# A change to a kernel

A Trainium2 kernel in raw Bass for eight cores. Each change is traced through the code before it is run; then its result is given, and at the end why.

## The inputs

From the reference program:

~~~python
D_MODEL = 1024
BATCH = 8
SEQ = 2048
DEPTH = 1
DEC_BATCH = 128
DEC_SEQ = 8
PAST_LEN = 16384
PAGE_SIZE = 128
D_CONV = D_MODEL
CONV_WIDTH = 3
POOL_WINDOWS = (2, 4, 8, 16)
N_POOL_GROUPS = len(POOL_WINDOWS)
D_POOL = D_MODEL
POOL_GROUP = D_POOL // N_POOL_GROUPS
POOL_BUF = max(POOL_WINDOWS) - 1
D_FF = 4 * D_MODEL
D_IN_ALL = 3 * D_CONV + D_POOL + 2 * D_MODEL
EPS = 1e-6
kernel_name = "gated_conv_pool_hybrid_step"
def setup_inputs(seed: int = 0) -> dict:
    key = jax.random.key(seed)
    ks = jax.random.split(key, 16)
    n = jax.random.normal
    f32 = jnp.float32
    return {
        "x_prompt": n(ks[0], (BATCH, SEQ, D_MODEL), f32),
        "x_sample": n(ks[1], (DEC_BATCH, DEC_SEQ, D_MODEL), f32),
        "state_conv": n(ks[2], (DEPTH, DEC_BATCH, CONV_WIDTH - 1, D_CONV), f32),
        "state_pool": n(ks[3], (DEPTH, DEC_BATCH, POOL_BUF, D_POOL), f32),
        "g_pre_mix": 1.0 + 0.05 * n(ks[4], (DEPTH, D_MODEL), f32),
        "w_in": n(ks[5], (DEPTH, D_MODEL, D_IN_ALL), f32) * D_MODEL ** -0.5,
        "b_gate": 0.1 * n(ks[6], (DEPTH, 2 * D_MODEL), f32),
        "w_conv": n(ks[7], (DEPTH, CONV_WIDTH, D_CONV), f32) * CONV_WIDTH ** -0.5,
        "w_out_conv": n(ks[8], (DEPTH, D_CONV, D_MODEL), f32) * D_CONV ** -0.5,
        "w_pool_group": n(ks[9], (DEPTH, N_POOL_GROUPS, POOL_GROUP, POOL_GROUP), f32) * POOL_GROUP ** -0.5,
        "pool_scale": 1.0 + 0.05 * n(ks[10], (DEPTH, D_POOL), f32),
        "w_o": n(ks[11], (DEPTH, D_MODEL, D_MODEL), f32) * D_MODEL ** -0.5,
        "g_post_mix": 1.0 + 0.05 * n(ks[12], (DEPTH, D_MODEL), f32),
        "g_pre_mlp": 1.0 + 0.05 * n(ks[13], (DEPTH, D_MODEL), f32),
        "w_up": n(ks[14], (DEPTH, D_MODEL, D_FF), f32) * D_MODEL ** -0.5,
        "w_down": n(ks[15], (DEPTH, D_FF, D_MODEL), f32) * D_FF ** -0.5,
        "g_post_mlp": 1.0 + 0.05 * n(jax.random.fold_in(key, 99), (DEPTH, D_MODEL), f32),
    }
~~~

## The kernel

This version passes the check below. Parts that the changes do not touch are left out, as marked.

~~~python
import numpy as np
from contextlib import ExitStack
import concourse.bass as bass
import concourse.mybir as mybir
from concourse.bass_utils import run_bass_kernel_spmd
F32 = mybir.dt.float32
BF16 = mybir.dt.bfloat16
ALU = mybir.AluOpType
AF = mybir.ActivationFunctionType
SZ = {F32: 4, BF16: 2}
D = 1024
KC = 8
# ... lines 13 to 25 left out
O_SPT = O_T + 24832
O_M = O_SPT + 7680
O_S = O_M + 18432
AR_BYTES = 210112
NCH = 33
O_W = 138432
LOW = 8
O_WPG = O_W + NCH * 2048
SLOT = {}
# ... lines 35 to 48 left out
def mix_no(m, tg):
    return 2 * m + tg if tg < 2 else 16 + 3 * m + (tg - 2)
def tile_group(i):
    return i // 4
def program_order():
# ... lines 54 to 71 left out
    s.append(("xtr", 0))
# ... lines 73 to 75 left out
    s.append(("xtr", 1))
    s.append(("cbanks", ((0, 0),)))
    tiles(0, 0)
    s.append(("xtr", 2))
    tiles(0, 1)
    tiles(1, 0)
    s.append(("xnorm", 3))
    tiles(1, 1)
    tiles(0, 2)
    tiles(1, 2)
    s.append(("xtr", 3))
    tiles(2, 0, 1, 2)
    s.append(("cmm", 0, 0, 384, 512, (0, 1, 2)))
    s.append(("xnorm", 4))
    s.append(("cew_a", 0, 0))
    s.append(("cbanks", ((1, 0),)))
    s.append(("cmm", 1, 0, 0, 512, (0,)))
    s.append(("xtr", 4))
    s.append(("cmm", 1, 0, 0, 512, (1, 2)))
    s.append(("cew_b", 0, 0))
    s.append(("xnorm", 5))
    s.append(("xnorm", 6))
    s.append(("cbanks", ((0, 1),)))
    s.append(("cmm", 0, 1, 0, 128, (0, 1, 2)))
    s.append(("xtr", 5))
# ... lines 101 to 106 stand in the diff
    s.append(("cmm", 0, 1, 256, 384, (0, 1, 2)))
    s.append(("xtr", 7))
    s.append(("cmm", 0, 1, 384, 512, (0, 1, 2)))
    weights(*[("a", 0, j, c) for j in range(4, 8) for c in range(3)])
    s.append(("wpg",))
    s.append(("cew_a", 1, 0))
    s.append(("cew_b", 1, 0))
    s.append(("cew_a", 0, 1))
    s.append(("cew_b", 0, 1))
    def conv(j, tg):
        s.append(("cbanks", ((j, tg),)))
        s.append(("cmm", j, tg, 0, TGS[tg][1], (0, 1, 2)))
        s.append(("cew_a", j, tg))
        s.append(("cew_b", j, tg))
    conv(1, 1)
    weights(("u", 0, 0), ("m", 0, 0))
    conv(2, 0)
    conv(2, 1)
    ahead = {0: [("u", 0, 1)], 2: [("m", 0, 1)], 4: [("m", 0, 2), ("u", 0, 2)], 6: [("m", 0, 3)], 8: [("m", 0, 4)]}
    for n, (j, tg) in enumerate((j, tg) for j in range(3, 8) for tg in (0, 1)):
        weights(*ahead.get(n, ()))
        if n < 9:
            s.append(("xnorm", 8 + n))
# ... lines 130 to 143 stand in the diff
    ahead = {(1, 0): [("m", 0, 5)], (2, 0): [("m", 0, 6), ("m", 0, 7)], (3, 0): [("a", 1, 0)],
             (4, 0): [("a", 1, 1), ("a", 1, 2)], (5, 0): [("a", 1, 3)], (6, 0): [("a", 1, 4)], (7, 0): [("o", 0)]}
    for m in range(8):
        for tg in HTG[0]:
            weights(*ahead.get((m, tg), ()))
# ... lines 149 to 154 stand in the diff
        for tg in HTG[1]:
            weights(*ahead.get((j, tg), ()))
            conv(j, tg)
            if tg == 2 and j > 0:
                s.append(("second", j - 1))
            elif tg == 3:
                s.append(("mixout", j))
                s.append(("first", j))
    weights(("u", 1, 2))
    for j in range(2):
        for tg in HTG[1]:
            s.append(("u", j, tg))
            if (j, tg) == (0, 3):
                s.append(("second", 7))
    ahead = {(0, 2): [("m", 1, 3)], (1, 2): [("m", 1, 4)], (2, 2): [("u", 1, 3), ("m", 1, 5)], (3, 2): [("m", 1, 6)],
             (4, 2): [("m", 1, 7)]}
    for m in range(8):
        for tg in HTG[1]:
            weights(*ahead.get((m, tg), ()))
            if (m, tg) == (6, 2):
                s.append(("upload", 0, 0))
            s.append(("m", m, tg))
            if m < 6:
                s.append(("u", m + 2, tg))
            if (m, tg) == (5, 4):
                s.append(("states",))
                for t in (8, 9, 10, 11, 12, 16):
                    s.append(("xr", t))
# ... lines 183 to 186 left out
    for n, i in enumerate(range(8, NT)):
        if n == 1:
            s.append(("upload", 0, 1))
        if n == 0:
            for t in (13, 14, 15):
                s.append(("xr", t))
# ... lines 193 to 286 left out
        self.wait = {}
# ... lines 288 to 290 left out
    def take(self, key, after, hold=False):
# ... lines 292 to 307 left out
def plan_banks(order):
    B = Banks()
    for u in order:
        kind, a = u[0], u[1:]
# ... lines 312 to 314 left out
        elif kind == "xtr":
            B.take(("xtr", a[0]), (("evT", a[0]),))
            B.end(("xtr", a[0]))
# ... lines 318 to 326 left out
        elif kind == "m":
            for c, end in enumerate(("sig", "sig", "mA", "mB")):
                B.take(("m",) + a + (c,), ((end, mix_no(*a), c) if c < 2 else (end, mix_no(*a)),))
# ... lines 330 to 384 left out
def prod(xs):
    r = 1
    for x in xs:
        r *= int(x)
    return r
class Events:
# ... lines 391 to 401 left out
    def tick(self, engine, *event):
        return self.up(engine + "_done", 1, event)
    def land(self, buffer, *event):
        return self.up("dma_" + buffer, 16, event)
    def at(self, *event):
        name, value = self.known[event] if self.known is not None else ("pe_done", 1)
        return self.sem(name), value
# ... lines 409 to 412 left out
    def wait_ge(self, sem, value):
        if self.seen.get(sem.name, 0) < value:
            self.seen[sem.name] = value
            self.eng.wait_ge(sem, value)
def view(t, boff, dt, shape):
    n = prod(shape)
    e0 = boff // 2
    ap = t[:, e0:e0 + n * SZ[dt] // 2]
    if dt != BF16:
        ap = ap.bitcast(dt)
    if len(shape) == 2:
        ap = ap.rearrange("p (a b) -> p a b", b=shape[1])
    elif len(shape) == 3:
        ap = ap.rearrange("p (a b c) -> p a b c", b=shape[1], c=shape[2])
    return ap
def write_program(nc, known):
    def din(name, shape):
        return nc.dram_tensor(name, list(shape), F32, kind="ExternalInput").ap()
    def dout(name, shape):
        return nc.dram_tensor(name, list(shape), F32, kind="ExternalOutput").ap()
    x_p = din("x_p", [NP, D])
    x_s = din("x_s", [128, D])
# ... lines 435 to 440 stand in the diff
    w_a = din("w_a", [8, 128, 3, 1024])
    w_u = din("w_u", [4, 128, 2, 1024])
    w_m = din("w_m", [8, 128, 3, 1024])
    w_pg = din("w_pg", [128, 2048])
    w_o = din("w_o", [2, 128, 4096])
    w_up3 = din("w_up3", [8, 128, 3072])
    w_up1 = din("w_up1", [8, 128, 1024])
    w_dn = din("w_dn", [4, 4, 128, 2048])
    y_p = dout("y_p", [NP, D])
    y_s = dout("y_s", [128, D])
    ncp = dout("ncp", [128, KC * 2])
    npp = dout("npp", [128, KC * 15])
    ncs = dout("ncs", [128, KC * 32])
    nps = dout("nps", [128, KC * 240])
    x1_d = nc.dram_tensor("x1_d", [NT, 128, D], F32, kind="Internal").ap()
    def x_rows(i):
        return x_p[i * 128:(i + 1) * 128, :] if i < 16 else x_s[:, :]
    def y_rows(i):
        return y_p[i * 128:(i + 1) * 128, :] if i < 16 else y_s[:, :]
    def to_all(v):
        return bass.AP(v.tensor, 0, [[0, 128], [1, D]])
    stack = ExitStack()
    with stack:
# ... lines 464 to 473 left out
        EV = Events(nc, stack, known)
        at, tick, land = EV.at, EV.tick, EV.land
        ORDER = program_order()
        BANK = plan_banks(ORDER)
        def arv(off, dt, shape):
            return view(AR, off, dt, shape)
# ... lines 480 to 484 left out
        def h_tile(i):
            h = 0 if i < 8 else 1
            l = i * 128 - HBASE[h]
            return HH[h][:, :, l:l + 128]
        ApT = arv(O_A, BF16, [KC, 1152])
        mgT = arv(O_M, BF16, [KC, 1152])
# ... lines 491 to 493 left out
            return CS[:, col:col + n]
        stat_col = {}
        def stat(*key):
            if key not in stat_col:
                stat_col[key] = len(stat_col) % NSTAT
            return STAT[:, stat_col[key]:stat_col[key] + 1]
        for u in ORDER:
            if u[0] == "xnorm":
                stat("x", u[1])
            elif u[0] == "first":
                stat("mix", u[1])
            elif u[0] == "second":
                stat("x1", u[1])
            elif u[0] == "d3" and u[1] == 1:
                stat("y", 16)
            elif u[0] == "d5":
                for i in range(4):
                    stat("y", 8 * u[1] + i)
                    stat("r", u[1], i)
            elif u[0] == "d6":
                for i in range(4):
                    stat("l", u[1], i)
        def bank(*key):
# ... lines 517 to 529 stand in the diff
        USX = [arv(O_T + 14528 + i * 1472, F32, [16, 23]) for i in range(2)]
        TMPC = arv(O_T + 17472, F32, [16])
        PB = arv(O_T + 17536, F32, [527])
        QB = arv(O_T + 19648, F32, [527])
        PSX = arv(O_T + 21760, F32, [16, 23])
        QSX = arv(O_T + 23232, F32, [16, 23])
        SPT = arv(O_SPT, F32, [KC, 240])
        IDF = arv(O_T + 9504, F32, [128])
        o = O_S + 5376
        GPM = arv(o + 16384, F32, [D])
        GPL = arv(o + 20480, F32, [D])
        XR = [[o + i * 4096 for i in range(3)],
# ... lines 542 to 547 stand in the diff
            return arv(MT[i // 8 if i < 16 else 1][i % 2], dt, [D])
        def hn_slot(i):
            return i % 5 if i < 8 else i % 4
        def hn(i):
            return arv(HN[0 if i < 8 else 1][hn_slot(i)], BF16, [D])
        def conv_w(h, j, c):
            off = SLOT[("a", 0, j, c)] if h == 0 else SLOT[("a", 1, j)] + c
            return arv(O_W + off * 2048, BF16, [KC, 128])
        def w_chunk(key, c):
            return arv(O_W + (SLOT[key] + c) * 2048, BF16, [KC, 128])
        def w_out(nh):
            return arv(O_W + SLOT[("o", nh)] * 2048, BF16, [KC, 512])
        def w_rows(key):
            if key[0] == "a":
                return (w_a[key[2]][:, key[3]:key[3] + 1, :], 1) if key[1] == 0 else (w_a[key[2]], 3)
            if key[0] == "u":
                return w_u[key[2]], 2
            if key[0] == "m":
                return w_m[key[2]], 3
            return w_o[key[1]], 4
        W0, W1, W2, W3 = (144576 + i * 16384 for i in range(4))
        O_Y = 100352
        LAY = [
# ... lines 571 to 581 left out
        GPO = arv(0, F32, [D])
        XL = (4096, 8192, 12288, 43008, 47104, 75776, 79872, 38912,
              8192, 43008, 47104, 75776, 79872, 34816, 38912, 67584, 4096)
        SMT = arv(12288, F32, [D])
        SA = arv(133120, BF16, [32, 128])
        JUNK = arv(141312, BF16, [D])
# ... lines 588 to 607 left out
        def y_at(u, n=1):
            return arv(O_Y + u * 1024, BF16, [n * 512])
        def xl_at(i):
            return arv(XL[i], F32, [D])
        def t1v(half, i, side=None):
            off = LAY[half]["t1"][i]
            return arv(off, F32, [D]) if side is None else arv(off + side * 2048, F32, [512])
        def cr2v(half, i):
            return arv(LAY[half]["cr2"][i], F32, [512])
        def cl2v(half, i):
            return arv(LAY[half]["cl2"][i], F32, [512])
        def z_buffer(j, tg):
            return ZX if (half_of(tg), j) == (0, 2) else Z[j % 2]
        u_prompt = [u[1:] for u in ORDER if u[0] == "u" and TGS[u[2]][2] == "p"]
        u_place = {ju: n for n, ju in enumerate(u_prompt)}
        def uc_buffer(j, tg):
            return UC[u_place[j, tg] % 3]
        def tensor_program(e):
            w = Waiter(e)
            def bank_free(*key):
                for event in BANK.wait[key]:
                    w.wait_ge(*at(*event))
# ... lines 630 to 636 stand in the diff
                    w.wait_ge(*at("w", ("a", 0, j, c) if h == 0 else ("a", 1, j)))
                    wt = conv_w(h, j, c)
                    for k in range(KC):
                        mm = e.matmul(bank("conv", j, tg, c)[:, lo:hi], wt[:, k, :], hk(k, c0 + lo, c0 + hi),
                                      start=(k == 0), stop=(k == KC - 1))
                    mm.then_inc(*tick("pe", "conv", conv_no(j, tg), c))
            def pool_product(j, tg):
                h, (c0, n, kind) = half_of(tg), TGS[tg]
                bank_free("u", j, tg)
                w.wait_ge(*at("w", ("u", h, j // 2)))
                wt = w_chunk(("u", h, j // 2), j % 2)
                for k in range(KC):
                    mm = e.matmul(bank("u", j, tg)[:, 0:n], wt[:, k, :], hk(k, c0, c0 + n),
                                  start=(k == 0), stop=(k == KC - 1))
                mm.then_inc(*tick("pe", "u", j, tg))
            def mix_products(m, tg):
                h, (c0, n, kind) = half_of(tg), TGS[tg]
                l0, g = c0 - HBASE[half_of(tg)], m // 2
                q = mix_no(m, tg)
                w.wait_ge(*at("w", ("m", h, m)))
                for b, c in ((0, 1), (1, 2)):
                    bank_free("m", m, tg, b)
# ... lines 659 to 674 left out
                mm.then_inc(*tick("pe", "Bp", q))
            def out_product(i):
                l = i * 128 - HBASE[0 if i < 8 else 1]
                w.wait_ge(*at("merge", mix_no(7, tile_group(i))))
# ... lines 679 to 861 left out
            for u in ORDER:
# ... lines 863 to 869 left out
                elif kind == "xtr":
                    turned = bank("xtr", a[0]).bitcast(BF16)
                    bank_free("xtr", a[0])
                    w.wait_ge(*at("xn", a[0]))
                    for k in range(KC):
                        tr = e.transpose(turned[:, k * 128:(k + 1) * 128],
                                         XN[a[0] % 3][:, k * 128:(k + 1) * 128], IDB[:, :])
# ... lines 877 to 905 left out
        def scalar_program(e):
            w = Waiter(e)
            def square_sum(junk, x, ss, *event):
                e.activation(junk, x, AF.Square, accum_out=ss).then_inc(*tick("act", "sq", *event))
                w.wait_ge(*at("sq", *event))
                e.activation(ss, ss, AF.Sqrt, bias=cs(C_EPS), scale=1.0 / D).then_inc(*tick("act", "root", *event))
            def conv(j, tg, part):
# ... lines 913 to 932 left out
                if part == "a":
                    if tg == 2 and j == 0:
                        w.wait_ge(*at("merge", mix_no(7, 1)))
# ... lines 936 to 979 left out
            def gates(m, tg):
                n, q = TGS[tg][1], mix_no(m, tg)
# ... lines 982 to 1026 left out
                    e.activation(ubuf(half, "t", n), bank("b", half, n),
                                 AF.Relu).then_inc(*tick("act", "c21", half, n))
            def up_c12(half, b):
                for f in range(2):
                    n = 2 * b + f
                    x = ubuf(half, "c", n)
                    w.wait_ge(*at("c12", half, n))
                    e.activation(x, x, AF.Relu).then_inc(*tick("act", "rl", half, n))
                    w.wait_ge(*at("rl", half, n))
                    if (half, n) == (0, 4):
                        w.wait_ge(*at("x1_out", 13))
                    elif (half, n) == (0, 8):
                        w.wait_ge(*at("x1_out", 11))
                        w.wait_ge(*at("x1_out", 12))
                    elif (half, n) == (0, 13):
                        w.wait_ge(*at("turned", 13))
                        w.wait_ge(*at("turned", 16))
                    e.activation(act_at(n, 2), x, AF.Square).then_inc(*tick("act", "rq2", half, n))
            e.dma_start(out=CS[:, 0:64], in_=consts).then_inc(*land("const", "const"))
            for u in ORDER:
                kind, a = u[0], u[1:]
                if kind == "setup":
                    w.wait_ge(*at("eps"))
# ... lines 1050 to 1059 stand in the diff
                    pool(*a)
                elif kind == "m":
                    gates(*a)
                elif kind == "first":
                    i = a[0]
                    if i == 8:
                        w.wait_ge(*at("merge", mix_no(7, 3)))
                    if i > 1:
                        w.wait_ge(*at("x1", i - 2))
                    w.wait_ge(*at("mix", i, 1))
                    square_sum(mt(i, BF16), pair("o", i), stat("mix", i), "mix", i)
                elif kind == "second":
                    i = a[0]
                    turns = 5 if i < 8 else 4
                    if i - turns >= (0 if i < 8 else 8):
                        w.wait_ge(*at("turned", i - turns))
                    w.wait_ge(*at("x1", i))
                    if i == 8:
                        w.wait_ge(*at("nps_out"))
                    square_sum(hn(i), xr(i), stat("x1", i), "x1", i)
                elif kind == "new":
                    up_new(*a)
                elif kind == "fin" and a[2] == 2:
# ... lines 1083 to 1109 left out
                elif kind == "d3":
# ... lines 1111 to 1118 left out
                    if half == 1:
# ... lines 1120 to 1122 left out
                        square_sum(JUNK, SMT, stat("y", 16), "y", 16)
                elif kind == "d5":
                    half = a[0]
                    for i in range(4):
# ... lines 1127 to 1130 left out
                        square_sum(JUNK, t1v(half, i), stat("y", t), "y", t)
                        w.wait_ge(*at("C22", half, i))
                        e.activation(JUNK[:, HF[0]], cr2v(half, i), AF.Square,
                                     accum_out=stat("r", half, i)).then_inc(*tick("act", "sq_r", half, i))
                elif kind == "d6":
                    half = a[0]
                    for i in range(4):
                        s1 = stat("l", half, i)
# ... lines 1139 to 1144 left out
                        e.activation(s1, s1, AF.Sqrt, bias=stat("r", half, i),
                                     scale=1.0 / D).then_inc(*tick("act", "root_l", half, i))
            w.wait_ge(*at("yl", 15, 1))
            e.dma_start(out=y_rows(15)[:, HF[1]], in_=cr2v(1, 3)).then_inc(*land("yl1_last", "out_r", 15))
        def vector_program(e):
            w = Waiter(e)
            def reciprocal(ss, root, *event):
                w.wait_ge(*at(root, *event))
                e.reciprocal(ss, ss).then_inc(*tick("dve", "rstd", *event))
                w.wait_ge(*at("rstd", *event))
            def conv(j, tg, part):
# ... lines 1156 to 1175 left out
                if part == "a":
                    w.wait_ge(*at("conv", no, 1))
                    w.wait_ge(*at("xv", no))
                    e.tensor_tensor(z(2, 2 + nn), flat(bank("conv", j, tg, 1)), flat(xv),
                                    ALU.mult).then_inc(*tick("dve", "z", no))
# ... lines 1181 to 1184 left out
                e.scalar_tensor_tensor(flat(tcv), z(1, 1 + nn), cs(C_WC + 8 + j), flat(tcv), ALU.mult,
                                       ALU.add).then_inc(*tick("dve", "cv1", no))
                w.wait_ge(*at("cv1", no))
                e.scalar_tensor_tensor(flat(tcv), z(2, 2 + nn), cs(C_WC + 16 + j), flat(tcv), ALU.mult,
# ... lines 1189 to 1191 left out
                e.tensor_tensor(out, flat(bank("conv", j, tg, 2)), flat(tcv),
                                ALU.mult).then_inc(*tick("dve", "Ap", no))
            def pool(j, tg):
# ... lines 1195 to 1220 left out
                else:
# ... lines 1222 to 1238 left out
                    e.scalar_tensor_tensor(out, sl(uc, 15, end), -float(win), sl(total, 15, end), ALU.mult,
                                           ALU.add).then_inc(*tick("dve", *done))
                if tg == 0:
# ... lines 1242 to 1244 left out
                    else:
                        nf = win - 1
                        w.wait_ge(*at("late"))
                        e.tensor_tensor(TMPC[:, 0:nf], total[:, 15:15 + nf], FAC[:, g, 0:nf],
                                        ALU.mult).then_inc(*tick("dve", "first_sums", j))
                        w.wait_ge(*at("first_sums", j))
                        e.scalar_tensor_tensor(plT[:, pj, 0:nf], uc[:, 15:15 + nf], -float(win), TMPC[:, 0:nf],
                                               ALU.mult, ALU.add).then_inc(*tick("dve", "pooled", j, tg))
            def merge(m, tg):
                h, (c0, n, kind), q = half_of(tg), TGS[tg], mix_no(m, tg)
# ... lines 1255 to 1258 left out
                e.tensor_tensor(s1, bank("m", m, tg, 2)[:, 0:n], s1, ALU.mult).then_inc(*tick("dve", "mA", q))
                w.wait_ge(*at("late"))
                w.wait_ge(*at("Bp", q))
                w.wait_ge(*at("sig", q, 1))
                e.scalar_tensor_tensor(s2, bank("m", m, tg, 3)[:, 0:n], cs(C_PS + m), s2, ALU.mult,
                                       ALU.mult).then_inc(*tick("dve", "mB", q))
# ... lines 1265 to 1306 left out
            def relu_square(x, n, half, q):
                e.scalar_tensor_tensor(act_at(n, q), x, 0.0, x, ALU.max, ALU.mult).then_inc(
# ... lines 1309 to 1335 left out
                             (("dn", half, 3, pc), ("D5", half, 3), ("b0", half, pc)), pc)
            def sums_b1(half):
                for pc in range(4):
                    after = (("dn", half, 3, pc),) if half == 0 else (("dn", 1, 3, pc), ("smp2", 3))
                    down_sum("b1", half, 1, 3, 1, after + (("b0", half, pc),), pc)
            def sums_b2(half):
                for pc in range(4):
                    down_sum("b2", half, 2, 2, 0, (("b0b", half, pc), ("D2", half, 3)), pc)
            def out_scale(x, t):
                ss = stat("y", t)
                reciprocal(ss, "root", "y", t)
                w.wait_ge(*at("gpo"))
                e.scalar_tensor_tensor(x, x, ss, GPO, ALU.mult, ALU.mult).then_inc(*tick("dve", "mlpn", t))
            for u in ORDER:
                kind, a = u[0], u[1:]
                if kind == "setup":
                    e.memset(cs(C_EPS), EPS).then_inc(*tick("dve", "eps"))
                    w.wait_ge(*at("ident"))
                    e.tensor_copy(IDB[:, :], IDF).then_inc(*tick("dve", "idb"))
                    for z in Z + [ZX]:
                        e.memset(z[:, 0:2], 0.0).then_inc(*tick("dve", "z_zero"))
                elif kind == "xnorm":
# ... lines 1358 to 1364 stand in the diff
                    w.wait_ge(*at("const"))
                    scale = bass.AP(CS, C_GM, [[72, 128], [1, KC], [0, 128]])
                    e.tensor_tensor(h_tile(i), bank("xtr", i).bitcast(BF16).rearrange("p (k t) -> p k t", t=128),
                                    scale, ALU.mult).then_inc(*tick("dve", "evT", i))
                elif kind in ("cew_a", "cew_b"):
                    conv(*a, kind[4])
                elif kind == "late_setup":
                    w.wait_ge(*at("iota"))
                    for g, win in enumerate(POOL_W):
                        e.tensor_scalar(FAC[:, g, :], FAC[:, 4, :], float(win), None, ALU.min).then_inc(
                            *tick("dve", "late"))
                        w.wait_ge(*at("const"))
                        e.tensor_scalar(cs(C_PS + 2 * g, 2), cs(C_PS + 2 * g, 2), 1.0 / win, None, ALU.mult).then_inc(
                            *tick("dve", "fac_min", g))
                        w.wait_ge(*at("fac_min", g))
                        e.reciprocal(FAC[:, g, :], FAC[:, g, :]).then_inc(*tick("dve", "fac_rec", g))
                        w.wait_ge(*at("fac_rec", g))
                        e.tensor_scalar(FAC[:, g, :], FAC[:, g, :], float(win), None, ALU.mult).then_inc(
                            *tick("dve", "late"))
                elif kind == "u":
                    pool(*a)
                elif kind == "m":
                    merge(*a)
                elif kind == "first":
                    i = a[0]
                    reciprocal(stat("mix", i), "root", "mix", i)
                    w.wait_ge(*at("gpm"))
                    e.scalar_tensor_tensor(mt(i, F32), pair("o", i), stat("mix", i), GPM, ALU.mult,
                                           ALU.mult).then_inc(*tick("dve", "mixn", i))
                    if i > 7:
                        w.wait_ge(*at("xr", i))
                        w.wait_ge(*at("mixn", i))
                        e.tensor_tensor(xr(i), mt(i, F32), xr(i), ALU.add).then_inc(*tick("dve", "x1", i))
                elif kind == "second":
                    i = a[0]
                    reciprocal(stat("x1", i), "root", "x1", i)
                    w.wait_ge(*at("gpl"))
                    e.scalar_tensor_tensor(hn(i), xr(i), stat("x1", i), GPL, ALU.mult,
                                           ALU.mult).then_inc(*tick("dve", "hn", i))
# ... lines 1404 to 1407 left out
                elif kind == "fin" and a[2] == 2:
                    half, b, part = a
                    for n in (2 * b, 2 * b + 1):
# ... lines 1411 to 1419 left out
                        e.tensor_tensor(act_at(n, 0), x, x, ALU.mult).then_inc(*tick("dve", "rq0", half, n))
# ... lines 1421 to 1482 left out
                elif kind == "d5":
                    half = a[0]
                    for i in range(4):
                        out_scale(t1v(half, i), 8 * half + i)
                        x, s0 = cr2v(half, i), stat("r", half, i)
# ... lines 1488 to 1491 left out
                        e.tensor_scalar(s0, s0, 1.0 / D, EPS, ALU.mult, ALU.add).then_inc(*tick("dve", "s0e", half, i))
                        w.wait_ge(*at("C22", half, i))
                        e.tensor_tensor(x, x, GPO[:, HF[1]], ALU.mult).then_inc(*tick("dve", "gp1", half, i))
                elif kind == "d6":
                    half = a[0]
                    for i in range(4):
                        t, s1 = 8 * half + 4 + i, stat("l", half, i)
                        w.wait_ge(*at("D4", half, i))
                        w.wait_ge(*at("sq_l", half, i))
                        e.tensor_tensor(cl2v(half, i), bank("db", half, i), GPO[:, HF[0]],
                                        ALU.mult).then_inc(*tick("dve", "gp0", half, i))
# ... lines 1503 to 1506 left out
                        for side, x in ((0, cl2v(half, i)), (1, cr2v(half, i))):
                            e.scalar_tensor_tensor(x, x, s1, xl_at(t)[:, HF[side]], ALU.mult,
                                                   ALU.add).then_inc(*tick("dve", "yl", t, side))
        def gpsimd_program(e):
            w = Waiter(e)
            def load_block(key):
# ... lines 1513 to 1531 left out
                elif key == ("m", 0, 5):
                    w.wait_ge(*at("Bp", mix_no(0, 1)))
                    w.wait_ge(*at("u", 1, 1))
                elif key == ("m", 0, 6):
                    w.wait_ge(*at("Bp", mix_no(0, 1)))
                    w.wait_ge(*at("u", 3, 1))
                elif key == ("m", 0, 7):
                    w.wait_ge(*at("u", 3, 1))
                    w.wait_ge(*at("Bp", mix_no(1, 1)))
                elif key == ("a", 1, 0):
                    w.wait_ge(*at("Bp", mix_no(2, 1)))
                elif key == ("a", 1, 1):
                    w.wait_ge(*at("u", 5, 1))
                elif key == ("a", 1, 2):
                    w.wait_ge(*at("Bp", mix_no(3, 1)))
                elif key == ("a", 1, 3):
                    w.wait_ge(*at("Bp", mix_no(4, 1)))
                elif key == ("a", 1, 4):
                    w.wait_ge(*at("u", 7, 1))
                elif key == ("o", 0):
                    w.wait_ge(*at("Bp", mix_no(6, 1)))
                elif key == ("o", 1):
                    w.wait_ge(*at("Bp", mix_no(7, 1)))
# ... lines 1555 to 1568 left out
                elif key == ("m", 1, 4):
                    w.wait_ge(*at("Bp", mix_no(0, 4)))
                elif key == ("u", 1, 3):
                    w.wait_ge(*at("Bp", mix_no(1, 4)))
                elif key == ("m", 1, 5):
                    w.wait_ge(*at("u", 3, 4))
                elif key in (("m", 1, 6), ("m", 1, 7)):
                    w.wait_ge(*at("Bp", mix_no(key[2] - 4, 4)))
                    w.wait_ge(*at("u", 5, 4))
                off = O_W + SLOT[key] * 2048
                n_ = [n, 1024] if len(rows.shape) == 3 else [n * 1024]
                e.dma_start(out=arv(off, BF16, n_), in_=rows).then_inc(*land("w%d" % SLOT[key], "w", key))
            def load_up(half, b):
                if half == 0 and b == 0:
                    w.wait_ge(*at("Bp", mix_no(5, 4)))
                elif half == 0 and b < 3:
                    w.wait_ge(*at("Bp", mix_no(7, 4)))
# ... lines 1586 to 1595 left out
                e.dma_start(out=arv(LAY[half]["raw"][b % 3], BF16, [3072]), in_=w_up3[b]).then_inc(
                    *land("ur%d" % (b % 3), "up3", half, b))
# ... lines 1598 to 1601 left out
                e.dma_start(out=arv(LAY[half]["a22"][b % 4], BF16, [1024]), in_=w_up1[b]).then_inc(
                    *land("ua%d" % (b % 4), "up1", half, b))
            def load_down(half, q, pc):
# ... lines 1605 to 1638 left out
                e.dma_start(out=bq(half, q, 4 * pc, 4), in_=w_dn[q, pc]).then_inc(
                    *land("dn%d_%d" % (q, pc), "dn", half, q, pc))
# ... lines 1641 to 1644 left out
            for u in ORDER:
# ... lines 1646 to 1655 left out
                elif kind == "wpg":
                    e.dma_start(out=WPG[:, :, :, :], in_=w_pg).then_inc(*land("wpg", "wpg"))
                elif kind == "first" and a[0] < 8:
                    i = a[0]
                    w.wait_ge(*at("xr", i))
                    w.wait_ge(*at("mixn", i))
                    e.tensor_tensor(xr(i), mt(i, F32), xr(i), ALU.add).then_inc(*tick("pool", "x1", i))
# ... lines 1663 to 1666 left out
                elif kind == "fin" and a[2] == 4:
                    half, b, part = a
                    for n in (2 * b, 2 * b + 1):
# ... lines 1670 to 1677 left out
                        e.tensor_tensor(act_at(n, 1), t, t, ALU.mult).then_inc(*tick("pool", "rq1", half, n))
                elif kind == "upsmp":
# ... lines 1680 to 1684 left out
                    e.tensor_tensor(SA[:, 4 * b:4 * b + 4, :], t, t, ALU.mult).then_inc(*tick("pool", "sqs", b))
                elif kind == "d3" and a[0] == 1:
                    out_add(SMT, 16)
                elif kind == "d5":
                    for i in range(4):
                        out_add(t1v(a[0], i), 8 * a[0] + i)
        def sync_program(e):
            w = Waiter(e)
            def load_x1(*tiles):
                for t in tiles:
                    w.wait_ge(*at("x1_out", t))
                    if t < 3:
                        w.wait_ge(*at("M3", 0, 15))
                    elif t in (3, 4, 5, 6):
                        w.wait_ge(*at("D3", 0, 3))
                    elif t == 7:
                        w.wait_ge(*at("D6", 0, 3))
                    elif t == 16:
                        w.wait_ge(*at("y", 0))
                    elif t == 8:
                        w.wait_ge(*at("y", 1))
                    elif t < 13:
                        w.wait_ge(*at("D3", 1, 3))
                    else:
                        w.wait_ge(*at("D6", 1, 3))
# ... lines 1710 to 1716 stand in the diff
                elif i == 8:
                    w.wait_ge(*at("turned", 5))
                    w.wait_ge(*at("turned", 6))
                elif i == 9:
                    w.wait_ge(*at("turned", 3))
                    w.wait_ge(*at("turned", 7))
                elif i < 13:
                    w.wait_ge(*at("pooled", 7, 4))
                    w.wait_ge(*at("nps_out"))
                elif i < 16:
                    w.wait_ge(*at("Bp", mix_no(7, 4)))
                else:
                    w.wait_ge(*at("pooled", 7, 4))
                e.dma_start(out=xr(i), in_=x_rows(i)).then_inc(*land("xr%d" % (i % 9), "xr", i))
            for u in ORDER:
                kind, a = u[0], u[1:]
                if kind == "xload":
                    i = a[0]
                    if i == 4:
# ... lines 1736 to 1751 stand in the diff
                    load_xr(a[0])
                elif kind == "second":
                    i = a[0]
                    w.wait_ge(*at("x1", i))
                    e.dma_start(out=x1_d[i, :, :], in_=xr(i)).then_inc(*land("x1s%d" % (i % 6), "x1_out", i))
                    if i + 3 < 8:
                        load_xr(i + 3)
                    w.wait_ge(*at("Bp", mix_no(7, 1 if i < 8 else 4)))
                    w.wait_ge(*at("hn", i))
                    e.dma_start_transpose(out=h_tile(i), in_=hn(i)).then_inc(*land("ts%d" % (i % 6), "turned", i))
                elif kind == "states":
                    w.wait_ge(*at("z_last", 7, 3))
                    e.dma_start(out=ncp, in_=ZO[:, :, :]).then_inc(*land("so0", "ncp_out"))
                    w.wait_ge(*at("u_last", 7, 3))
                    e.dma_start(out=npp, in_=UO[:, :, :]).then_inc(*land("so1", "npp_out"))
                    w.wait_ge(*at("z_last", 7, 4))
                    e.dma_start(out=ncs, in_=SCT[:, :, :]).then_inc(*land("so2", "ncs_out"))
                    w.wait_ge(*at("u_last", 7, 4))
                    e.dma_start(out=nps, in_=SPT[:, :, :]).then_inc(*land("so3", "nps_out"))
                elif kind == "d0":
                    if a[0] == 0:
                        w.wait_ge(*at("M3", 0, 15))
                        e.dma_start(out=GPO, in_=to_all(g_post_mlp)).then_inc(*land("gpo", "gpo"))
# ... lines 1775 to 1777 left out
                elif kind == "d3" and a[0] == 1:
                    w.wait_ge(*at("y", 16))
                    e.dma_start(out=y_rows(16), in_=SMT).then_inc(*land("y16", "out", 16))
                elif kind == "d4":
                    load_x1(*((3, 4, 5, 6) if a[0] == 0 else (9, 10, 11, 12)))
                elif kind == "d5":
                    load_x1(*((7,) if a[0] == 0 else (13, 14, 15)))
                    for i in range(4):
                        t = 8 * a[0] + i
                        w.wait_ge(*at("y", t))
                        e.dma_start(out=y_rows(t), in_=t1v(a[0], i)).then_inc(*land("y%d" % i, "out", t))
                elif kind == "d6":
                    for i in range(4):
                        t = 8 * a[0] + 4 + i
                        w.wait_ge(*at("yl", t, 0))
                        e.dma_start(out=y_rows(t)[:, HF[0]], in_=cl2v(a[0], i)).then_inc(*land("yl0_%d" % i, "out_l", t))
                        if t < 15:
                            w.wait_ge(*at("yl", t, 1))
                            e.dma_start(out=y_rows(t)[:, HF[1]], in_=cr2v(a[0], i)).then_inc(
                                *land("yl1_%d" % i, "out_r", t))
# ... lines 1798 to 1807 left out
        vector_program(nc.vector)
        gpsimd_program(nc.gpsimd)
        sync_program(nc.sync)
        return EV.value
def build_program():
    counts = write_program(bass.Bass("TRN2", target_bir_lowering=False), None)
    nc = bass.Bass("TRN2", target_bir_lowering=False)
    write_program(nc, counts)
    return nc
_NC_CACHE = {}
def kernel(**inputs):
    f = lambda a: np.ascontiguousarray(np.asarray(a, dtype=np.float32))
    x_prompt = f(inputs["x_prompt"])
    x_sample = f(inputs["x_sample"])
    state_conv = f(inputs["state_conv"])[0]
    state_pool = f(inputs["state_pool"])[0]
    col = lambda v: f(v).reshape(-1, 128).T
    w_in = f(inputs["w_in"]).reshape(KC, 128, 6, 8, 128)
    cols = lambda s: w_in[:, :, s].transpose(2, 1, 0, 3)
    xv_, b_, c_, u_, gc_, gp_ = (cols(s) for s in range(6))
    oc_ = f(inputs["w_out_conv"]).reshape(KC, 128, 8, 128).transpose(2, 1, 0, 3)
    wide = lambda w, n: f(w).reshape(-1, KC, 128, n, 512)
    up_ = f(inputs["w_up"]).reshape(2, 4, 128, 8, 2, 2, 128).transpose(3, 2, 5, 0, 4, 1, 6).reshape(8, 128, 4, 1024)
# ... lines 1831 to 1836 stand in the diff
        "w_a": f(np.stack([xv_, c_, b_], axis=2)).reshape(8, 128, 3, 1024),
        "w_u": f(u_.reshape(4, 2, 128, KC, 128).transpose(0, 2, 1, 3, 4)).reshape(4, 128, 2, 1024),
        "w_m": f(np.stack([oc_, gc_, gp_], axis=2)).reshape(8, 128, 3, 1024),
        "w_pg": f(f(inputs["w_pool_group"]).reshape(4, 2, 128, 256).transpose(2, 0, 1, 3)).reshape(128, 2048),
        "w_o": f(wide(inputs["w_o"], 2).transpose(0, 3, 2, 1, 4)).reshape(2, 128, 4096),
        "w_up3": f(up_[:, :, :3]).reshape(8, 128, 3072),
        "w_up1": f(up_[:, :, 3]).reshape(8, 128, 1024),
        "w_dn": f(f(inputs["w_down"]).reshape(4, 4, 2, 128, 2, 512).transpose(2, 4, 0, 3, 1, 5)).reshape(4, 4, 128, 2048),
    }
    in_maps = []
    for c in range(NCORES):
        m = dict(shared)
        m["x_p"] = x_prompt[c]
        m["x_s"] = x_sample[16 * c:16 * (c + 1)].reshape(128, D)
        m["st_conv"] = f(state_conv[16 * c:16 * (c + 1)].reshape(32, KC, 128).transpose(2, 1, 0))
        m["st_pool"] = f(state_pool[16 * c:16 * (c + 1)].reshape(240, KC, 128).transpose(2, 1, 0))
        in_maps.append(m)
    if "nc" not in _NC_CACHE:
        _NC_CACHE["nc"] = build_program()
    nc = _NC_CACHE["nc"]
    res = run_bass_kernel_spmd(nc, in_maps, core_ids=list(range(NCORES)))
    R = res.results
    back = lambda a, n: np.asarray(a).reshape(128, KC, n).transpose(2, 1, 0).reshape(n, D)
    y_prompt = np.stack([R[c]["y_p"] for c in range(NCORES)], axis=0)
    y_sample = np.concatenate([R[c]["y_s"].reshape(16, 8, D) for c in range(NCORES)], axis=0)
    ncp = np.stack([back(R[c]["ncp"], 2) for c in range(NCORES)], axis=0)[None]
    npp = np.stack([back(R[c]["npp"], 15) for c in range(NCORES)], axis=0)[None]
    ncs = np.concatenate([back(R[c]["ncs"], 32).reshape(16, 2, D) for c in range(NCORES)], axis=0)[None]
    nps = np.concatenate([back(R[c]["nps"], 240).reshape(16, 15, D) for c in range(NCORES)], axis=0)[None]
    return tuple(np.ascontiguousarray(a, dtype=np.float32) for a in (y_prompt, y_sample, ncp, npp, ncs, nps))
~~~

## The check

Each version is built for the chip and then run in the instruction-level simulator with its race detector on. The run must end, and the outputs must be finite and agree with the reference within bounds. A version can fail by a data race, a semaphore race, a deadlock, NaN or inf, wrong values, a read of memory that it has not written, or a refusal by the build. The simulator fills memory that was never written with NaN and refuses most reads of bytes that still belong to an earlier tile.

## Change 1, to the kernel above

~~~diff
--- before.py
+++ after.py
@@ -101,6 +101,7 @@
     s.append(("cmm", 0, 1, 128, 256, (0, 1, 2)))
     s.append(("xnorm", 7))
     weights(*[("a", 0, 3, c) for c in range(3)])
+    s.append(("gin",))
     for i in range(8, 11):
         s.append(("xload", i))
     s.append(("xtr", 6))
@@ -130,14 +131,10 @@
             if 11 + n < NT:
                 s.append(("xload", 11 + n))
         conv(j, tg)
-        if n > 0:
-            s.append(("xtr", 7 + n))
         if n == 1:
             s.append(("late_setup",))
     weights(("u", 0, 3))
     s.append(("b0_loads",))
-    for i in range(3):
-        s.append(("xr", i))
     for j in range(2):
         for tg in HTG[0]:
             s.append(("u", j, tg))
@@ -149,6 +146,12 @@
             s.append(("m", m, tg))
             if m < 6:
                 s.append(("u", m + 2, tg))
+            if 2 * m + tg < 9:
+                s.append(("xturn", 8 + 2 * m + tg))
+            elif 2 * m + tg == 9:
+                s.append(("row_loads",))
+                for i in range(3):
+                    s.append(("xr", i))
     ahead = {(0, 2): [("o", 1)], (1, 2): [("a", 1, 5)], (2, 2): [("a", 1, 6)], (3, 2): [("a", 1, 7)],
              (4, 2): [("u", 1, 0)], (5, 2): [("m", 1, 0), ("u", 1, 1)], (6, 2): [("m", 1, 1)], (7, 2): [("m", 1, 2)]}
     for j in range(8):
@@ -435,6 +438,7 @@
     st_conv = din("st_conv", [128, KC, 32])
     st_pool = din("st_pool", [128, KC, 240])
     consts = din("consts", [128, 64])
+    g_pre_mix = din("g_pre_mix", [D])
     g_post_mix = din("g_post_mix", [D])
     g_pre_mlp = din("g_pre_mlp", [D])
     g_post_mlp = din("g_post_mlp", [D])
@@ -517,13 +521,17 @@
             return PS[:, BANK.of[key], :]
         def pair(*key):
             return bass.AP(PS, BANK.of[key] * 512, [[4096, 128], [1, D]])
-        XS = [arv(O_M + i * 4096, F32, [D]) for i in range(11)]
+        XS = [arv(O_M + i * 4096, F32, [D]) for i in range(10)]
         Z = [arv(O_T + i * 4112, F32, [1028]) for i in range(2)]
         ZX = arv(O_SPT, F32, [1028])
         ZSX = [arv(O_T + 8224 + i * 640, F32, [16, 10]) for i in range(2)]
         XV = [arv(O_T + 9504 + i * 2048, F32, [512]) for i in range(2)]
         TCV = [arv(O_T + 13600 + i * 2048, F32, [512]) for i in range(2)]
         XN = [arv(O_T + 17696 + i * 2048, BF16, [D]) for i in range(3)]
+        XT = [arv(off, BF16, [D]) for off in [O_M + 28672 + i * 2048 for i in range(6)] +
+              [O_M + 24576, O_M + 26624, O_S + 5376 + 32768]]
+        XT_AFTER = (7, 7, 8, 8, 9, 9, 7, 7, 7)
+        GIN = arv(O_M + 40960, F32, [D])
         UC = [arv(O_T + i * 2112, F32, [527]) for i in range(3)]
         S1 = [arv(O_T + 6336 + i * 2048, F32, [512]) for i in range(2)]
         S2 = [arv(O_T + 10432 + i * 2048, F32, [512]) for i in range(2)]
@@ -542,6 +550,8 @@
               [143360, 147456, 76992, 81088, 85184, 55296, 38912, 47104, 63488]]
         MT = [[o + 12288, O_S], [68800, O_S]]
         HN = [[o + 24576 + i * 2048 for i in range(5)], [89280, 91328, 72896, 74944]]
+        def xs(i):
+            return XS[i if i < 10 else (i - 10) % 6]
         def xr(i):
             return arv(XR[0][i % 3] if i < 8 else XR[1][i - 8], F32, [D])
         def mt(i, dt):
@@ -630,7 +640,7 @@
             def conv_products(j, tg, lo, hi, blocks):
                 h, c0 = half_of(tg), TGS[tg][0]
                 for i in range((c0 + lo) // 128, (c0 + hi + 127) // 128):
-                    w.wait_ge(*at("evT", i))
+                    w.wait_ge(*at("evT" if i < 8 else "x_turned", i))
                 for c in blocks:
                     if lo == 0:
                         bank_free("conv", j, tg, c)
@@ -1050,10 +1060,12 @@
                     e.activation(STAT[:, 63:64], cs(C_EPS), AF.Sqrt).then_inc(*tick("act", "root_table"))
                 elif kind == "xnorm":
                     i = a[0]
-                    if i > 2:
+                    if 2 < i < 8:
                         w.wait_ge(*at("tr", i - 3))
+                    elif i > 7:
+                        w.wait_ge(*at("xn", XT_AFTER[i - 8]))
                     w.wait_ge(*at("x", i))
-                    square_sum(XN[i % 3], XS[i % 11], stat("x", i), "x", i)
+                    square_sum(XN[i % 3] if i < 8 else XT[i - 8], xs(i), stat("x", i), "x", i)
                 elif kind in ("cew_a", "cew_b"):
                     conv(*a, kind[4])
                 elif kind == "u":
@@ -1358,7 +1370,12 @@
                     i = a[0]
                     ss = stat("x", i)
                     reciprocal(ss, "root", "x", i)
-                    e.tensor_scalar(XN[i % 3], XS[i % 11], ss, None, ALU.mult).then_inc(*tick("dve", "xn", i))
+                    if i < 8:
+                        e.tensor_scalar(XN[i % 3], xs(i), ss, None, ALU.mult).then_inc(*tick("dve", "xn", i))
+                    else:
+                        w.wait_ge(*at("gin"))
+                        e.scalar_tensor_tensor(XT[i - 8], xs(i), ss, GIN, ALU.mult,
+                                               ALU.mult).then_inc(*tick("dve", "xn", i))
                 elif kind == "xtr":
                     i = a[0]
                     w.wait_ge(*at("tr", i))
@@ -1710,7 +1727,8 @@
                     e.dma_start(out=xl_at(t), in_=x1_d[t, :, :]).then_inc(*land("xl%d" % (t % 8 if t < 16 else 8), "xl", t))
             def load_xr(i):
                 if i < 3:
-                    w.wait_ge(*at("xn", 16))
+                    for t in ((14, 15, 8), (8, 9, 10), (10, 11, 12))[i]:
+                        w.wait_ge(*at("x_turned", t))
                 elif i < 8:
                     w.wait_ge(*at("x1_out", i - 3))
                     w.wait_ge(*at("hn", i - 3))
@@ -1736,16 +1754,30 @@
                         w.wait_ge(*at("w", ("a", 0, 0, 1)))
                     elif i == 8:
                         w.wait_ge(*at("w", ("a", 0, 3, 0)))
-                    elif i > 10:
-                        w.wait_ge(*at("xn", i - 11))
-                    e.dma_start(out=XS[i % 11], in_=x_rows(i)).then_inc(*land("x%d" % (i % 11), "x", i))
+                    elif i > 9:
+                        w.wait_ge(*at("xn", i - 10 if i < 16 else 10))
+                    e.dma_start(out=xs(i), in_=x_rows(i)).then_inc(
+                        *land("x%d" % (i if i < 10 else (i - 10) % 6), "x", i))
+                elif kind == "gin":
+                    w.wait_ge(*at("x", 7))
+                    e.dma_start(out=GIN, in_=to_all(g_pre_mix)).then_inc(*land("gin", "gin"))
+                elif kind == "xturn":
+                    i = a[0]
+                    if i == 8:
+                        w.wait_ge(*at("Bp", mix_no(0, 0)))
+                    w.wait_ge(*at("xn", i))
+                    e.dma_start_transpose(out=h_tile(i), in_=XT[i - 8]).then_inc(
+                        *land("tx%d" % (i % 3), "x_turned", i))
                 elif kind == "late_setup":
                     e.dma_start(out=SCT[:, :, :], in_=st_conv).then_inc(*land("stc", "stc"))
                 elif kind == "b0_loads":
                     w.wait_ge(*at("cv2", conv_no(2, 1)))
                     w.wait_ge(*at("z_last", 2, 1))
                     e.dma_start(out=SPT[:, :, :], in_=st_pool).then_inc(*land("stp", "stp"))
-                    w.wait_ge(*at("xn", 10))
+                elif kind == "row_loads":
+                    for i in (12, 13):
+                        w.wait_ge(*at("x_turned", i))
+                    w.wait_ge(*at("xn", 16))
                     e.dma_start(out=GPM, in_=to_all(g_post_mix)).then_inc(*land("gpm", "gpm"))
                     e.dma_start(out=GPL, in_=to_all(g_pre_mlp)).then_inc(*land("gpl", "gpl"))
                 elif kind == "xr":
@@ -1831,6 +1863,7 @@
     shared = {
         "consts": f(np.concatenate([col(inputs["b_gate"]), f(inputs["w_conv"]).reshape(3, 8, 128).transpose(2, 0, 1).reshape(128, 24),
                                     col(inputs["pool_scale"]), col(inputs["g_pre_mix"]), col(inputs["g_pre_mlp"])], axis=1)),
+        "g_pre_mix": f(inputs["g_pre_mix"]).reshape(D),
         "g_post_mix": f(inputs["g_post_mix"]).reshape(D),
         "g_pre_mlp": f(inputs["g_pre_mlp"]).reshape(D),
         "g_post_mlp": f(inputs["g_post_mlp"]).reshape(D),
~~~

### Trace

1. Hunks, in order.
 - `program_order` gains `gin`, loses `xtr` 8 to 16 and the early `xr`, and gains `xturn` 8 to 16, `row_loads` and `xr` 0 to 2 inside the half-0 `m` loop.
 - A DRAM input `g_pre_mix` is added.
 - `XS` shrinks from 11 to 10 slots. `XT` (nine bf16 rows), `XT_AFTER` and `GIN` are new, and `xs(i)` maps tiles to slots.
 - `conv_products` waits `x_turned` for tiles 8 and up.
 - ACT and DVE `xnorm` write `XT` for i > 7, with `GIN` folded in.
 - `load_xr` for i < 3 waits three `x_turned` events.
 - Sync gets new `xload` waits and semaphores, `gin` on `dma_gin`, `xturn` on `dma_tx0..2`, and `row_loads`.
 - The host supplies `g_pre_mix`.

2. Order and shapes. With `HTG[0]` as (0, 1), `2*m + tg` runs 0 to 15. Trip 0 appends `xturn` 8, trip 3 `xturn` 11, trip 8 `xturn` 16, and trip 9 `row_loads` and then `xr` 0 to 2. Each `dma_start_transpose` goes from a bf16 [128, 1024] row to `h_tile(i)`, the form that `second` uses for `hn(i)`. The Trainium skill's DMA page asks for a 2-byte dtype, an SBUF destination and HWDGE issue; all three hold. Only sync issues transposes, so that page's warning about two transposing streams does not apply.

3. Input slots. `xs(10)` to `xs(15)` are `XS[0]` to `XS[5]`, and `xs(16)` is `XS[0]`. The load of 10 waits `xn` 0, 15 waits `xn` 5, and 16 waits `xn` 10. ACT's square read precedes `root`, which DVE awaits before `xn`, so both readers are covered. Semaphore `x0` carries 0, 10 and 16: `xn` 0 and `xn` 10 each follow the wait on the previous load. Closed.

4. `XT` bytes, relative to `O_M`. `XT[0]` and `XT[1]` lie in `XS[7]` (28672 to 32768), `XT[2]` and `XT[3]` in `XS[8]`, `XT[4]` and `XT[5]` in `XS[9]`, and `XT[6]` and `XT[7]` in `XS[6]` (24576 to 28672). `XT_AFTER` is (7,7,8,8,9,9,7,7,7). Tile 8 waits `xn` 7, tile 10 waits `xn` 8, tile 12 waits `xn` 9, and tile 14 waits `xn` 7, which follows `xn` 6 in DVE's FIFO. `XT[8]` is 56576 to 58624, exactly `HN[0]` slot 4; nothing printed uses those bytes earlier. The slots are sound against the `XS` reads.

5. `GIN` is 40960 to 45056, the former `XS[10]`. Sync loads it after `x` 7, and DVE waits `gin` before its first read. Could `GPM` (40192 to 44288) or `GPL` (44288 to 48384) overwrite live bytes? `row_loads` names `xn` 16, the last `GIN` read, and `x_turned` 13 for `XT[5]` (38912 to 40960). The named events are the right ones; whether the semaphores prove them is step 7.

6. Residual rows. `XR[0]` slot 0 is 23808 to 27904 and overlaps `XS[5]`, `XT[6]` and `XT[7]` (tiles 14, 15). Slot 1 is 27904 to 32000: tiles 15, 8, 9. Slot 2 is 32000 to 36096: tiles 9, 10, 11. The triples `(14, 15, 8)`, `(8, 9, 10)`, `(10, 11, 12)`, taken cumulatively on sync, name all of these. `MT[0][0]` (36096 to 40192) covers tiles 11, 12 and 13. ACT writes it after `mix` 0, which PE issues after conv(0,2) and conv(0,3) have named `x_turned` 8 to 15, provided that HTG[1] starts with 2, 3.

7. Completion semaphores of the transposes. The line is `land("tx%d" % (i % 3), "x_turned", i)`, and `land` adds 16 per DMA:
 - `tx2`: tile 8 at 16, 11 at 32, 14 at 48.
 - `tx0`: tile 9 at 16, 12 at 32, 15 at 48.
 - `tx1`: tile 10 at 16, 13 at 32, 16 at 48.
 Does anything hold the issue of 11 until 8 has landed? The `xturn` branch holds `at("Bp", mix_no(0, 0))` for i == 8 only, then `at("xn", i)`, then the DMA. `xn` 11 comes from DVE's `xnorm` in the conv loop, which has no dependence on transpose 8. Each tile has its own `XT` row, so slot reuse adds no wait either. Sync's first `x_turned` wait is in `row_loads`, after all nine are issued. PE's first is conv(0,2), also later in program order and gating no `xturn`.

8. Does the queue itself order them? The Trainium skill's DMA page says HWDGE completion is not FIFO per issuing engine, and that two DMAs in flight on one semaphore can let a wait pass before the earlier one has fully landed. It asks for one semaphore per in-flight slot. Here up to three transposes share each semaphore.

9. The first such wait, by hand. `row_loads` waits `x_turned` 12, so `tx0` ≥ 32. In flight on `tx0` are 9, 12 and 15, 48 in all. Portions of all three can make 32 while 12 is still reading `XT[4]`. The wait for 13, `tx1` ≥ 32, has the same shape with 10, 13 and 16. After it, `GPM` is written over the last 768 bytes of `XT[5]`. PE's wait for tile 8, `tx2` ≥ 16, can likewise be met with portions of 11 or 14.

10. Contrast with rotations whose ordering lines are visible. `ts%d` repeats after six tiles, but ACT waits `turned` at i − 5 for tiles 5 to 7 (i − 4 for tiles 12 to 16) before writing `hn(i)`, and sync waits `hn` i before issuing. With tile 6 sharing `ts0` with tile 0, the chain through tiles 1 and 0 needs `turned` 0, required when `hn(5)` was formed. `tx%d` lacks any such chain. The body of `Events.up` is left out, but the wait and increment names printed here show one shared name.

11. Remaining places. PE no longer writes banks for `xtr` 8 to 16, and their `evT` readers in `conv_products` are replaced. The `XN` reuse wait is now for i < 8, where `tr` still exists. Half-1 pool and mix products follow convolutions that name all tiles. No cycle appears: sync's `Bp` wait for (0, 0) needs only half-0 work, and `xturn` needs nothing that waits on it. `b0_loads` losing `xn` 10 leaves `SPT` guarded by `cv2` and `z_last`.

12. Weighing. Addresses, slots and named dependencies hold up, and the numbers should come out right when the transposes land in order. What is not ordered is the increment of tile i + 3 against the wait for tile i on the same `tx` semaphore; it exists on every schedule as a missing edge. The byte overlaps of steps 5 and 9 would be races only as its consequence. The forecast is a semaphore race on `dma_tx0..2`; a pass remains possible if the simulator treats the single queue's completions as ordered.

Verdict before the run: it fails with a semaphore race (chance of passing: 22 in 100).

### Result

The version failed with a semaphore race.

~~~text
SemaphoreRace: SP (I-9797) waits for semaphore $129 dma_tx0 >= 32, which can be met by SP (I-9783) (incremented it to 16), SP (I-9788) (incremented it to 32) and also by SP (I-9788) (incremented it to 32), SP (I-9794) (incremented it to 48): on hardware the wait may pass after either.
~~~

## Trying a fix

Steps 7 to 9 found it. SP (I-9797) is the wait for `x_turned` 12, `dma_tx0` >= 32; I-9783, I-9788 and I-9794 are the transposes of tiles 9, 12 and 15. A repair must hold each issue until tile i - 3 has landed, which adds no semaphore.

~~~diff
--- before.py
+++ after.py
@@ -1767,4 +1767,6 @@
                         w.wait_ge(*at("Bp", mix_no(0, 0)))
                     w.wait_ge(*at("xn", i))
+                    if i > 10:
+                        w.wait_ge(*at("x_turned", i - 3))
                     e.dma_start_transpose(out=h_tile(i), in_=XT[i - 8]).then_inc(
                         *land("tx%d" % (i % 3), "x_turned", i))
~~~

Sync now sees 16 before the second transpose on each `tx` semaphore is issued and 32 before the third. A later increment therefore follows the increments that any earlier wait counted, on PE as well as on sync. The added waits need only transposes already issued, so they form no cycle, and the semaphore count stays the same. The remaining risk is a byte overlap or a left-out dependency that the first race hid; the printed addresses give no sign of one. Chance of passing: 82 in 100.

The patched version passed the check.

The pass confirms that the order now closes the `tx` race and that no second fault showed; the patched version was not run on a chip. The patch cures the fault; what it gives up is having more than three of these transposes in flight at once. The sentence "A repair must hold each issue" above is too strong: one semaphore per tile would also do, and tiles 8 to 10 need no such wait.

## Why change 1 failed

The rule that decides the case is in the Trainium skill's DMA page: when two DMAs in flight share one semaphore, a wait meant for the earlier one can pass before it has fully landed, since completion is not FIFO per issuing engine and a later DMA's early engine increments fill the count. An increment that such a wait did not count is safe only when it is ordered after the wait or after the increments that the wait counted.

Before the change, tiles 8 to 16 were transposed on PE and copied into `h_tile` by DVE, and `conv_products` waited for `evT`. No DMA increment entered that count.

A chip could be harmed: without the repair, the wait for tile 12 may pass while that tile's transpose still reads `XT[4]`, the one on `dma_tx1` while tile 13 still reads `XT[5]`, whose last 768 bytes `GPM` overwrites, and PE's waits before its input has landed. No chip run shows it.

The trace in hindsight. The forecast was right, with the right cause. Steps 7 to 9 decided it, and step 9 picked the reported wait.

Step 5's ranges for `GPM` and `GPL` stand when recounted: relative to `O_M`, `O_S` is 18432, so `o` is 18432 + 5376 = 23808, and 16384 and 20480 more give 40192 and 44288.

The pass of the patched version supports the byte overlaps and named events of steps 4 to 6 in the simulator. Step 6 assumed the order of `HTG[1]`, step 10 noted the unseen `Events.up`, and step 4 relied on printed uses only.

To carry over. When DMAs move onto semaphores chosen by an index modulo n, and a wait counts only some of the DMAs on its semaphore, check that what the issuing engine has waited for, itself or through another engine's event, shows that the DMA n places earlier has landed before the next one on that semaphore is issued; one queue does not by itself order their completions.
